# A change to a kernel

A Trainium2 kernel in raw Bass. Each change is traced through the code before it is run; then its result is given, and at the end why.

## The inputs

From the reference program:

~~~python
D_MODEL = 2048
BATCH = 1
SEQ = 128
DEPTH = 1
DEC_BATCH = 1
DEC_SEQ = 512
PAST_LEN = 256
GRID_W = 64
N_HEADS = 16
Q_LORA = 512
KV_LORA = 256
D_NOPE = 128
D_ROPE = 64
D_V = 128
ROPE_FREQS = D_ROPE // 4
ROPE_BASE = 10000.0
Q_BLOCK = 128
GM_WIDTH = 2048
GM_GROUPS = 8
GM_GC = GM_WIDTH // GM_GROUPS
CHUNK = 128
N_EXPERTS = 16
D_FF_EXPERT = D_MODEL // 2
EC_FACTOR = 2
IN_SPLITS = (Q_LORA, KV_LORA, D_ROPE, GM_WIDTH, GM_WIDTH, D_MODEL, D_MODEL)
IN_WIDTH = sum(IN_SPLITS)
EPS = 1e-6
kernel_name = "hybrid_mla_gmlp_ec_diffusion_step"
_drawn_inputs = setup_inputs
def setup_inputs(seed: int = 0) -> dict:
    key = jax.random.key(seed)
    ks = jax.random.split(key, 32)
    f = jnp.float32
    nrm = lambda k, shape, s: jax.random.normal(k, shape, f) * s
    L, D, H = DEPTH, D_MODEL, N_HEADS
    return {
        'x_prompt': nrm(ks[0], (BATCH, SEQ, D), 1.0),
        'x_sample': nrm(ks[1], (DEC_BATCH, DEC_SEQ, D), 1.0),
        'c': nrm(ks[2], (DEC_BATCH, D), 1.0),
        'cache_ckv': nrm(ks[3], (DEC_BATCH, L, PAST_LEN, KV_LORA), 1.0),
        'cache_krope': nrm(ks[4], (DEC_BATCH, L, PAST_LEN, D_ROPE), 1.0),
        'c_ctx': nrm(ks[5], (D,), 1.0),
        'g_attn': 1.0 + nrm(ks[6], (L, D), 0.02),
        'g_ffn': 1.0 + nrm(ks[7], (L, D), 0.02),
        'w_ada': nrm(ks[8], (L, D, 6 * D), 0.5 * D ** -0.5),
        'b_ada': nrm(ks[9], (L, 6 * D), 0.02),
        'w_in': nrm(ks[10], (L, D, IN_WIDTH), D ** -0.5),
        'g_qa': 1.0 + nrm(ks[11], (L, Q_LORA), 0.02),
        'w_qb': nrm(ks[12], (L, Q_LORA, H * (D_NOPE + D_ROPE)), Q_LORA ** -0.5),
        'g_kv': 1.0 + nrm(ks[13], (L, KV_LORA), 0.02),
        'w_uk': nrm(ks[14], (L, KV_LORA, H, D_NOPE), KV_LORA ** -0.5),
        'w_uv': nrm(ks[15], (L, KV_LORA, H, D_V), KV_LORA ** -0.5),
        'w_o_mla': nrm(ks[16], (L, H * D_V, D), (H * D_V) ** -0.5),
        'g_sgu': 1.0 + nrm(ks[17], (L, GM_WIDTH), 0.02),
        'w_s': nrm(ks[18], (L, GM_GROUPS, CHUNK, CHUNK), CHUNK ** -0.5),
        'b_s': 1.0 + nrm(ks[19], (L, GM_GROUPS, CHUNK), 0.02),
        'w_o_gm': nrm(ks[20], (L, GM_WIDTH, D), GM_WIDTH ** -0.5),
        'w_out': nrm(ks[21], (L, D, D), D ** -0.5),
        'w_router': nrm(ks[22], (L, D, N_EXPERTS), D ** -0.5),
        'w_e1': nrm(ks[23], (L, N_EXPERTS, D, D_FF_EXPERT), D ** -0.5),
        'w_e3': nrm(ks[24], (L, N_EXPERTS, D, D_FF_EXPERT), D ** -0.5),
        'w_e2': nrm(ks[25], (L, N_EXPERTS, D_FF_EXPERT, D), D_FF_EXPERT ** -0.5),
        'g_final': 1.0 + nrm(ks[26], (D,), 0.02),
    }
def setup_inputs(seed=0):
    import zlib
    import numpy as np
    out = dict(_drawn_inputs(seed))
    spreads = {}
    factors = {'cache_ckv': 8.0,
     'cache_krope': 8.0,
     'g_attn': 2.893,
     'g_ffn': 8.0,
     'g_qa': 8.0,
     'w_qb': 2.703,
     'g_kv': 2.708,
     'w_uk': 3.105,
     'g_sgu': 8.0,
     'b_s': 8.0,
     'g_final': 2.896}
    for name, (base, spread) in spreads.items():
        noise = np.random.default_rng([zlib.crc32(name.encode()), seed]).standard_normal(out[name].shape)
        drawn = base * np.exp(spread * noise) if base else spread * noise
        out[name] = __import__('jax').numpy.asarray(drawn.astype(out[name].dtype))
    for name, factor in factors.items():
        out[name] = (out[name] * factor).astype(out[name].dtype)
    return out
~~~

## The kernel

This version passes the check below. Parts that the changes do not touch are left out, as marked.

~~~python
from contextlib import ExitStack
import numpy as np
import concourse.bass as bass
from concourse import mybir
ALU = mybir.AluOpType
ACT = mybir.ActivationFunctionType
AX = mybir.AxisListType
F32 = mybir.dt.float32
F32R = mybir.dt.float32r
U32 = mybir.dt.uint32
P = 128
D = 2048
KT = D // P
N_CTX, N_LAT = 128, 512
N_TOK = N_CTX + N_LAT
TT = N_TOK // P
N_PAST = 256
Q_LORA, KV_LORA, D_ROPE = 512, 256, 64
HEADS, D_NOPE, D_V = 16, 128, 128
D_Q = D_NOPE + D_ROPE
ROPE_FREQS = D_ROPE // 4
# ... lines 22 to 24 left out
EXPERTS, D_FF = 16, D // 2
CAP_LAT, CAP_CTX = 2 * N_LAT // EXPERTS, 2 * N_CTX // EXPERTS
SLOTS = CAP_LAT + CAP_CTX
NC = 512
KG = 4
PIECE = KG * NC
EPS = 1e-6
KEYT = (N_TOK + N_PAST) // P
N_KEY = KEYT * P
# ... lines 34 to 41 left out
        self.hi, self.split, self.used = sem(f"{name}_hi"), sem(f"{name}_split"), sem(f"{name}_used")
# ... lines 43 to 46 left out
    def new(self, name, shape, dtype):
        size = 4 * int(np.prod(shape[1:]))
        t = self.nc.alloc_sbuf_tensor_at(name, list(shape), dtype, offset=self.at)
        self.at += (size + 31) // 32 * 32
        assert self.at <= SBUF_TO, (name, self.at)
        return t
def phase_semaphores(ctx, nc, M):
    made = []
    ctx.callback(lambda: M.finished.append(made))
    def sem(name):
        made.append(nc.alloc_semaphore(name))
        return made[-1]
    return sem
def clear_finished(nc, M):
    while M.finished:
        nc.clear_and_free_semaphores(M.finished.pop())
# ... lines 63 to 72 left out
def product(pe, out, x_hi, x_lo, w_hi, w_lo, first, last):
    pe.matmul(out, x_hi, w_hi, start=first, stop=False)
    pe.matmul(out, x_hi, w_lo, start=False, stop=False)
    return pe.matmul(out, x_lo, w_hi, start=False, stop=last)
# ... lines 77 to 81 left out
def dense_piece(pe, st, n, g, wslot, W, x_hi, x_lo, acc, acc_ready, acc_free, evacuated, width=NC):
# ... lines 83 to 99 left out
def phase_front(nc, M, I, W, O):
    m = Map(nc, M.phase_at)
    hT_at = m.at
    M.hT_hi = m.new("hT_hi", [P, KT, N_TOK], F32R)
    M.hT_lo = m.new("hT_lo", [P, KT, N_TOK], F32R)
    M.hT_end = m.at
    half = 4 * (KT // 2) * N_TOK
# ... lines 107 to 115 left out
    M.qk_at = m.at
# ... lines 117 to 133 left out
    M.qaT_hi, M.qaT_lo = (m.new(f"qaT_{h}", [P, KG, N_TOK], F32R) for h in ("hi", "lo"))
    m.at = kr_at
    M.krT_hi, M.krT_lo = (m.new(f"krT_{h}", [P, N_KEY], F32R) for h in ("hi", "lo"))
# ... lines 137 to 142 left out
    M.wv_at = m.at = kr_at + 2 * 4 * N_KEY
# ... lines 144 to 159 left out
    M.hw_raw = [part.new(f"hw_raw{n}", [P, split_width(n) + (0 if n else 2 * HW_V)], F32) for n in range(2)]
    M.hw_hi, M.hw_lo = (part.new(f"hw_{h}", [P, 2, HW_K + HW_N + HW_R], F32R) for h in ("hi", "lo"))
    first = Map(nc, M.phase_at)
    M.third_v = [first.new(f"v_{h}2", [P, KEYT, D_V], F32R) for h in ("hi", "lo")]
    M.ckvT_hi, M.ckvT_lo = (first.new(f"ckvT_{h}", [P, 2, N_KEY], F32R) for h in ("hi", "lo"))
    M.rope_table = Map(nc, W.hi_at + 8 * PIECE).new("rope_cols_sb", [P, 2, N_TOK], F32)
    M.hw_in, M.kv_in, M.tab_in = [M.pool_sem("hw_in0"), M.pool_sem("hw_in1")], M.pool_sem("kv_in"), M.pool_sem("tab_in")
    N_CH = 2 + 4 * D // NC
# ... lines 168 to 171 left out
    ADA2_AT = [n for n in range(2 * KG, KG * N_CH - KG) if n not in (2 * KG + 1, 2 * KG + 3)]
    ADA2_AT = sorted(ADA2_AT + [n for n in range(10 * KG, KG * N_CH) if n % KG == 3 and n != 55][:BLOCKS * KT - len(ADA2_AT)])
# ... lines 174 to 180 stand in the diff
            sem(n) for n in ("ident0", "ident_ok", "pack_in", "c_sil", "c_zero", "c_ok", "one0", "one_ok"))
        x_in = [sem(f"x_in{b}") for b in range(3)]
# ... lines 183 to 188 left out
        acc_ready, acc_free = sem("in_acc_ready"), sem("in_acc_free")
        b_landed, b_acc, b_sum, b_row = [sem("ada2_in0"), sem("ada2_in1")], sem("ada2_acc"), sem("ada2_sum"), sem("ada2_row")
        st_sem = [M.pool_sem(f"in_store{t}") for t in range(TT)]
        b_in, mod_out = M.pool_sem("i_b_in"), M.pool_sem("i_mod_out")
        consts, consts2, past_in = M.pool_sem("qk_consts"), M.pool_sem("gm_consts"), M.pool_sem("past_in")
        ctx_out, gv_in, back_in = M.pool_sem("ctx_out"), M.pool_sem("gv_in"), M.pool_sem("qk_back_in")
        q_out, kv_out = [M.pool_sem(f"q_out{b}") for b in range(3)], [M.pool_sem(f"kv_out{b}") for b in range(2)]
        g_out = [M.pool_sem(f"gm_out{t}") for t in range(TT)]
        M.front_stored = [(st_sem[t], 16 * n_stores(N_CH)) for t in range(TT)] + [(mod_out, 64 * BLOCKS)]
        q_sq, q_var, q_std, q_inv, q_hat, q_tr, q_hi, q_lo = (sem(f"q_{n}") for n in ("sq", "var", "std", "inv", "hat", "tr", "hi", "lo"))
        k_sq, k_var, k_std, k_inv, k_hat, k_tr, k_hi, k_lo = (sem(f"k_{n}") for n in ("sq", "var", "std", "inv", "hat", "tr", "hi", "lo"))
# ... lines 200 to 206 stand in the diff
            return t[:, n % 2, 0:KG * WIDTH[n // KG]]
        def wait_chunk(engine, c, t):
# ... lines 209 to 212 left out
        @block.sync
        def _(sp):
            def load_x(t):
                if t >= 3:
                    sp.wait_ge(x_tr, 4 * (t - 2))
                sp.dma_start(x_row[t % 3][:], x_tile(I, t)).then_inc(x_in[t % 3], 16)
            def load_ada(n):
                if n >= 4:
                    sp.wait_ge(a_used, n - 3)
                sp.dma_start(W.stage[:, n % 4, :], I["w_ada1"][n // A1, n % A1]).then_inc(a_in[n % 4], 16)
# ... lines 223 to 471 left out
        def _(dve):
            def scaled(t):
# ... lines 474 to 642 left out
                if GU <= c < GA and g == 2:
                    gv_norm(c - GU)
# ... lines 645 to 651 stand in the diff
                pe.wait_ge(x_hat, t + 1)
                for q in range(4):
# ... lines 654 to 769 left out
            for c in range(1, N_CH):
                for g in range(KG):
# ... lines 772 to 781 left out
                        if GU < c <= GA and g == 1:
                            gm_turn(c - GU - 1, t)
# ... lines 784 to 789 stand in the diff
    return HW_K + HW_N + (0 if n % 2 else HW_R)
def load_head(sp, M, I, n):
    sp.dma_start(M.hw_raw[n % 2][:], I["w_heads_b" if n % 2 else "w_heads_a"][n // 2]).then_inc(M.hw_in[n % 2], 16)
def phase_heads(nc, M, I, W):
    raw, part_hi, part_lo = M.hw_raw, M.hw_hi, M.hw_lo
# ... lines 795 to 806 left out
    M.x_raw_at = M.phase_at + 4 * (2 * KT + KG) * N_TOK
    M.x_raw = Map(nc, M.x_raw_at).new("xT_raw", [P, 2, KG, N_TOK], F32)
    M.proj_w_in, M.proj_x_in = [M.pool_sem(f"proj_w_in{b}") for b in range(4)], [M.pool_sem(f"proj_x_in{b}") for b in range(2)]
    M.x_hi, M.x_lo = (Map(nc, M.phase_at + 4 * h * KT * N_TOK).new(f"xT_{name}", [P, KT, N_TOK], F32R) for h, name in enumerate(("hi", "lo")))
    M.first_w_lo = Map(nc, M.phase_at + 4 * 2 * KT * N_TOK).new("w_first_lo", [P, PIECE], F32R)
    m = Map(nc, M.phase_at)
    ckvT_hi, ckvT_lo = M.ckvT_hi, M.ckvT_lo
    m.at += 3 * 4 * 2 * N_KEY
    two = lambda name, shape: [[m.new(f"{name}_{h}{b}", shape, F32R) for h in ("hi", "lo")] for b in range(2)]
    qn, kn, v = two("qn", [P, N_TOK]), two("kn", [P, N_KEY]), two("v", [P, KEYT, D_V])
# ... lines 817 to 824 left out
    LT = N_LAT // P
# ... lines 826 to 832 stand in the diff
        rot_part, rot_sum, e_hi, e_lo = sem("rot_part"), sem("rot_sum"), sem("part_hi"), sem("part_lo")
# ... lines 834 to 844 stand in the diff
            return t[:, b, 0:HW_K]
# ... lines 846 to 860 left out
        def own(n):
            return slice(D_ROPE * (n % 2), D_ROPE * (n % 2) + D_ROPE)
        def lat_scores(a, u):
            return pair[(0, 2, 3, 0)[u] if a == HEADS - 1 else 2 + u % 2][:, :, 0:HALF]
        def ctx_scores(a):
            return pair[0 if a == HEADS - 1 else 2][:, 0, HALF:HALF + P]
        def cols(u):
            return slice(2 * (u % 2), 2 * (u % 2) + 1)
        @block.sync
        def _(sp):
            def next_head(n):
                sp.wait_ge(w_lo, n - 1)
                if n % 2 == 0:
# ... lines 874 to 886 stand in the diff
                    for n in range(1, KG):
                        sp.dma_start(W.stage[:, n, :], I["w_o_gm"][0, n]).then_inc(M.proj_w_in[n], 16)
                sp.wait_ge(o_ev, a + 1)
# ... lines 890 to 895 stand in the diff
        def _(act):
            def weights(n):
# ... lines 898 to 904 stand in the diff
                act.wait_ge(raw_in[0], 16 * (j + 1))
                if j:
                    act.wait_ge(pv, 2 * j)
                act.activation(wv[0][:], v_raw(), ACT.Copy).then_inc(wv_hi, 1)
            def evac_qn(n):
                act.wait_ge(pq, n + 1)
                act.activation(qn[n % 2][0][:].rearrange("p (c n) -> p c n", c=2), pair[0][:, :, 0:N_TOK // 2], ACT.Copy).then_inc(e_hi, 1)
            def evac_qr(n):
# ... lines 913 to 919 stand in the diff
                for h in range(2):
                    dst, src = v_halves(n, h)
                    ins = act.activation(dst[0], src, ACT.Copy)
                ins.then_inc(e_hi, 1)
            def exp(a, u):
# ... lines 925 to 927 left out
                act.activation(prob[u % 2][:].rearrange("p (c n) -> p c n", c=2), lat_scores(a, u), ACT.Exp, bias=red[:, 1, cols(u)],
                               scale=SM_SCALE, accum_out=red[:, 2, cols(u)]).then_inc(exp_ok, 1)
            def turn_hi(a, u):
# ... lines 931 to 934 left out
                if u == 0:
                    if a >= 2:
                        act.wait_ge(o_done, a - 1)
                    act.activation(pTc[a % 2][0][:], ctx_scores(a), ACT.Copy)
                act.activation(pT[a % 2][0][:, :, bass.ts(u, P)].rearrange("p (c k) q -> p c k q", c=2),
                               lat_scores(a, u).rearrange("p c (k q) -> p c k q", q=P), ACT.Copy).then_inc(pt_hi, 1)
# ... lines 941 to 950 left out
            def x_hi(k):
# ... lines 952 to 959 left out
            for a in range(LAST):
# ... lines 961 to 976 left out
                turn_hi(a, 2)
# ... lines 978 to 983 stand in the diff
            evac_v(LAST)
            turn_hi(LAST, 0)
            act.wait_ge(M.proj_x_in[0], 16)
            x_hi(0)
            x_hi(1)
            exp(LAST, 2)
            turn_hi(LAST, 1)
            x_hi(2)
            x_hi(3)
            exp(LAST, 3)
            evac_o(LAST - 1)
# ... lines 995 to 1001 stand in the diff
            lo = lambda out, src, hi: dve.tensor_tensor(out, src, hi.bitcast(F32), ALU.subtract)
            def weights(n):
                b = n % 2
                dve.wait_ge(w_hi, n + 1)
                w = slice(0, split_width(n))
                lo(part_lo[:, b, w], raw[b][:, w], part_hi[:, b, w]).then_inc(w_lo, 1)
            def weights_v(j):
                dve.wait_ge(wv_hi, j + 1)
                lo(wv[1][:], v_raw(), wv[0][:]).then_inc(wv_lo, 1)
            def evac_qn(n):
                dve.wait_ge(e_hi, 4 * n + 1 if n else 2)
                lo(qn[n % 2][1][:].rearrange("p (c n) -> p c n", c=2), pair[0][:, :, 0:N_TOK // 2],
                   qn[n % 2][0][:].rearrange("p (c n) -> p c n", c=2)).then_inc(e_lo, 1)
            def rotate(j):
# ... lines 1016 to 1021 left out
                dve.tensor_tensor(dst[:, toks], pair[1][:, j % 2, 0:N_TOK // 2], table[:, 0, toks], ALU.mult).then_inc(rot_part, 1)
# ... lines 1023 to 1040 left out
            def top(a, u):
# ... lines 1042 to 1073 left out
            for a in range(LAST):
# ... lines 1075 to 1083 left out
                top(a, 1)
                turn_lo(a, 0)
                divide(a, 1)
                if a + 2 < HEADS:
                    rotate(a + 2)
                top(a, 2)
# ... lines 1090 to 1093 left out
                top(a, 3)
                turn_lo(a, 2)
# ... lines 1096 to 1101 stand in the diff
            divide(LAST, 0)
            divide(LAST, 1)
            evac_v(LAST)
            turn_lo(LAST, 0)
            top(LAST, 2)
            turn_lo(LAST, 1)
            divide(LAST, 2)
            top(LAST, 3)
# ... lines 1110 to 1123 stand in the diff
        def _(pe):
            def proj_q(n):
                b = n % 2
                pe.wait_ge(w_lo, n + 1)
                pe.wait_ge(e_lo, 4 * n - 1 if n else 1)
                for half in range(2):
                    ins = q_half(pair[0], half, q_part(part_hi, b), q_part(part_lo, b))
                ins.then_inc(pq, 1)
            def proj_rope(j):
                if j >= 2:
                    pe.wait_ge(w_lo, 2 * (j // 2) + 1)
                    pe.wait_ge(e_lo, 4 * (j - 1))
                q_half(pair[1], j % 2, rope_part(part_hi), rope_part(part_lo)).then_inc(pr, 1)
            def q_half(out, half, hi, lo):
                c = bass.ts(half, N_TOK // 2)
                for k in range(KG):
                    ins = product(pe, out[:, half, 0:N_TOK // 2], hi[:, k, :], lo[:, k, :], M.qaT_hi[:, k, c], M.qaT_lo[:, k, c],
                                  k == 0, k == KG - 1)
# ... lines 1142 to 1152 stand in the diff
                        ins = product(pe, pair[0][:, half, 0:N_KEY // 2], k_part(part_hi, b)[:, bass.ts(k, P)],
                                      k_part(part_lo, b)[:, bass.ts(k, P)], ckvT_hi[:, k, c], ckvT_lo[:, k, c],
                                      k == 0, k == 1)
                ins.then_inc(pk, 1)
            def proj_v(n):
                if n:
                    pe.wait_ge(rot_sum, min(n + 2, HEADS))
                if n >= 2:
                    pe.wait_ge(o_ev, n - 1)
                pe.wait_ge(wv_lo, n // 2 + 1)
                for i, t in enumerate(v_tiles(n)):
                    for k in range(2):
                        ins = product(pe, v_bank(n)[:, i // 2, bass.ts(i % 2, 2 * D_V)], ckvT_hi[:, k, bass.ts(t, P)], ckvT_lo[:, k, bass.ts(t, P)],
                                      wv[0][:, k, :], wv[1][:, k, :], k == 0, k == 1)
                ins.then_inc(pv, 1)
            def scores(a, u):
                b = a % 2
                if u == 0:
                    pe.wait_ge(e_lo, 4 * a + 3)
# ... lines 1172 to 1200 left out
            def mix(a):
                b = a % 2
                pe.wait_ge(e_lo, 4 * a + 8 if a + 1 < HEADS else 4 * a + 4)
                pe.wait_ge(pt_lo, tile(a, 3))
                pe.wait_ge(rot_sum, min(a + 4, HEADS))
# ... lines 1206 to 1209 left out
                ins.then_inc(o_done, 1)
            def mix_last():
                a, b = HEADS - 1, (HEADS - 1) % 2
                v_hi, v_lo = v[(a + 1) % 3]
                pe.wait_ge(e_lo, 4 * a + 4)
                pe.wait_ge(pt_lo, tile(a, 2))
                pe.wait_ge(o_ev, a)
                product(pe, pair[1][:, 1, 0:N_CTX], v_hi[:, 0, :], v_lo[:, 0, :], pTc[b][0][:], pTc[b][1][:], True, True)
                for q in (slice(0, N_LAT - P), slice(N_LAT - P, N_LAT)):
                    if q.start:
                        pe.wait_ge(pt_lo, tile(a, 3))
                    out = pair[1][:, 1, N_CTX:N_CTX + P] if q.start else pair[1][:, 0, q]
                    for k in range(LAT_KEYS // P):
# ... lines 1223 to 1229 stand in the diff
            proj_v(0)
            LAST = HEADS - 1
            for a in range(LAST):
# ... lines 1233 to 1238 left out
                if a + 2 < HEADS:
                    proj_rope(a + 2)
                proj_k(a + 1)
# ... lines 1242 to 1244 left out
                    mix(a - 1)
                scores(a, 3)
# ... lines 1247 to 1252 stand in the diff
            proj_v(LAST)
            turn(LAST, 0)
# ... lines 1255 to 1261 left out
def phase_projects(nc, M, I, W):
    m = Map(nc, M.phase_at)
    x_hi, x_lo = M.x_hi, M.x_lo
# ... lines 1265 to 1267 left out
    x_raw = M.x_raw
# ... lines 1269 to 1279 left out
    M.logitT = m.new("logitT", [P, N_TOK], F32)
    M.stats = m.new("r_stats", [P, 4, TT], F32)
    M.softmax = m.new("r_softmax", [P, 4, TT], F32)
    M.logits = m.new("logits", [P, TT, EXPERTS], F32)
    M.part_sum = m.new("part_sum", [P, EXPERTS], F32)
# ... lines 1285 to 1292 left out
    M.xg = [[wide(first_xg[:, i, t, :]) for t in range(TT)] for i in range(2)]
    M.xg.append([wide(third_xg[:, t, :] if t < 4 else more[:, t, :]) for t in range(TT)])
    M.xg.append([wide(last_xg[:, t, :]) for t in range(TT)])
    N_CH = D // NC
    GM, MLA, OUT = range(3)
    XT = {GM: M.obT, MLA: M.oaT, OUT: M.mT}
    WT = {GM: I["w_o_gm"], MLA: I["w_o_mla"], OUT: I["w_out"]}
    PER = KG * N_CH
# ... lines 1301 to 1311 stand in the diff
        turn_out = [M.pool_sem(f"proj_turn_out{b}") for b in range(2)]
        res, tr, tr_ev = sem("res"), sem("tr"), sem("tr_ev")
        w_r_in, shift_in, ones_ok = sem("w_router_in"), sem("shift2_in"), sem("ones_ok")
        gain_in, gain_ok, xg_ok, sq_ok = M.pool_sem("proj_gain_in"), sem("gain2_ok"), sem("xg_ok"), sem("sq_ok")
# ... lines 1316 to 1325 stand in the diff
            return N_CH * s + i
        def wait_acc(engine, s, i, t):
            if t < TT - 1:
                engine.wait_ge(acc_ready, (TT - 1) * chunk(s, i) + t + 1)
            else:
                engine.wait_ge(w_used, KG * (chunk(s, i) + 1))
        def wait_free_group(engine, s, g):
            if s:
                engine.wait_ge(w_used, PER * s - KG + g + 1)
        def x_at(s, g):
            return KG * s + g
        @block.sync
        def _(sp):
            def load_w(n):
                sp.wait_ge(w_split, n - 3)
                sp.dma_start(stage(n), WT[n // PER][(n % PER) // KG, n % KG]).then_inc(w_in[n % 4], 16)
            def load_x(s, g):
                if x_at(s, g) >= 2:
                    sp.wait_ge(x_l, x_at(s, g) - 1)
                if s == MLA and g == 0:
                    for b in range(2):
                        sp.wait_ge(M.o_out[b], 16 * (HEADS // 2))
                if s == OUT:
                    for b in range(2):
# ... lines 1350 to 1356 stand in the diff
                s, r = n // PER, n % PER
# ... lines 1358 to 1371 left out
            for q in range(4):
                sp.wait_ge(w_split, N_PIECES - 3 + q)
                sp.dma_start(W.stage[:, q, :], I["w_e1"][0, q]).then_inc(M.ew_landed[q], 16)
        @block.gpsimd
        def _(pool):
# ... lines 1377 to 1390 left out
                pool.dma_start(g_row, I["g_ffn"][:, bass.ts(i, NC)].to_broadcast((P, NC))).then_inc(gain_in, 16)
# ... lines 1392 to 1397 stand in the diff
            for t in range(TT - 1):
# ... lines 1399 to 1401 left out
            for j in range(4):
# ... lines 1403 to 1408 stand in the diff
                        n = TT * i + t
# ... lines 1410 to 1438 left out
        def _(act):
# ... lines 1440 to 1458 left out
            def last_hi():
                wait_free_group(act, OUT, KG - 1)
                for t in range(TT):
                    n = TT * (N_CH - 1) + t
                    act.wait_ge(tr, n + 1)
                    act.activation(x_hi[:, KT - KG:KT, bass.ts(t, P)], ps[5 + n % 2][:].rearrange("p (j n) -> p j n", j=KG), ACT.Copy).then_inc(x_h, 1)
# ... lines 1465 to 1471 left out
            def xg_turned(i, t):
# ... lines 1473 to 1477 left out
                    dst, src = wide(xg_T), ps[5]
# ... lines 1479 to 1485 stand in the diff
            for n in range(KG, N_PIECES):
# ... lines 1487 to 1506 left out
            act.activation(ones[:, 0:1], M.ident[:, 0:1], ACT.Sqrt)
# ... lines 1508 to 1514 stand in the diff
        def _(dve):
            sub = lambda out, src, hi: dve.tensor_tensor(out, src, hi.bitcast(F32), ALU.subtract)
            def weights(n):
                dve.wait_ge(w_h, n + 1)
                sub(W.lo[:, n % 2, :], stage(n), W.hi[:, n % 2, :]).then_inc(w_split, 1)
            def x_part(s, g):
                dve.wait_ge(x_h, x_at(s, g))
                sub(x_lo[:, KG * g:KG * g + KG, :], x_raw[:, g % 2], x_hi[:, KG * g:KG * g + KG, :]).then_inc(x_l, 1)
            def last_lo():
                for t in range(TT):
                    dve.wait_ge(x_h, 3 * KG - 2 + t + 1)
                    sub(x_lo[:, KT - KG:KT, bass.ts(t, P)], ps[5 + (TT * (N_CH - 1) + t) % 2][:].rearrange("p (j n) -> p j n", j=KG),
                        x_hi[:, KT - KG:KT, bass.ts(t, P)]).then_inc(x_l, 1)
            def gains(i):
                dve.wait_ge(gain_in, 48 * (i + 1))
                for r in range(2):
                    dve.scalar_tensor_tensor(gain[:, r, :], gain[:, r, :], 1.0, g_row, ALU.add, ALU.mult).then_inc(gain_ok, 1)
# ... lines 1532 to 1540 left out
            def shift_products():
# ... lines 1542 to 1544 left out
                for r in range(2):
                    dve.tensor_tensor(shift_w[:, :, r, :], w_rp[:], shift_c[:, r, :].rearrange("p (k e) -> p k e", e=1).to_broadcast((P, KT, EXPERTS)),
                                      ALU.mult).then_inc(shift_mul, 1)
            def last_added(t):
# ... lines 1549 to 1551 left out
                dve.tensor_tensor(M.logitT[:, bass.ts(t, P)], M.logitT[:, bass.ts(t, P)], ps[L_BANK[t]][:, 0:P], ALU.add).then_inc(logit_sum, 1)
            def logit_added(i):
# ... lines 1554 to 1556 left out
                for a, b, src in ((0, P, ps[6][:, 0:P]), (P, N_TOK, ps[7][:])):
                    if i:
                        ins = dve.tensor_tensor(M.logitT[:, a:b], M.logitT[:, a:b], src, ALU.add)
# ... lines 1560 to 1562 left out
            def row_stats():
                dve.wait_ge(sq_ok, TT * N_CH)
                dve.tensor_tensor(squares[:, 0:2, :], squares[:, 0:2, :], squares[:, 2:4, :], ALU.add).then_inc(sum2, 1)
# ... lines 1566 to 1572 stand in the diff
                dve.reciprocal(M.stats[:, 3, :], M.stats[:, 2, :]).then_inc(inv, 1)
                dve.wait_ge(inv, 1)
                dve.wait_ge(logit, TT * N_CH + 1)
                dve.tensor_tensor(M.logits[:], ps[0][:, 0:TT * EXPERTS].rearrange("p (t e) -> p t e", e=EXPERTS), by_tile(M.stats[:, 3, :]), ALU.mult).then_inc(scaled, 1)
# ... lines 1577 to 1584 stand in the diff
                if s == OUT:
                    dve.wait_ge(gate_in, 32 * (i + 1))
                for t in range(TT):
                    wait_acc(dve, s, i, t)
                    dve.wait_ge(side_in[t], 16 * (c + 1 if s == GM else 2 * c + 2 - N_CH if s == MLA else c + 1 + N_CH))
                    if s == OUT:
                        if i + t:
                            dve.wait_ge(res, TT * c + t)
                        dve.tensor_tensor(res_tmp, ps[t][:], gate[:, min(t, 1), :], ALU.mult).then_inc(acc_free, 1)
                        dve.wait_ge(acc_free, TT * c + t + 1)
                        dve.tensor_tensor(side[:, t, :], side[:, t, :], res_tmp, ALU.add).then_inc(res, 1)
# ... lines 1596 to 1599 left out
                    elif s == MLA:
                        dve.tensor_tensor(side[:, t, :], ps[t][:], side[:, t, :], ALU.mult).then_inc(acc_free, 1)
                        dve.wait_ge(acc_free, TT * c + t + 1)
                        dve.tensor_tensor(more[:, t, :], side[:, t, :], more[:, t, :], ALU.add).then_inc(res, 1)
                    else:
# ... lines 1605 to 1612 stand in the diff
            for n in range(KG, N_PIECES):
                weights(n)
# ... lines 1615 to 1647 left out
        @block.tensor
        def _(pe):
            def dense(n, t):
                s, i, g = n // PER, (n % PER) // KG, n % KG
                c = chunk(s, i)
                if t == 0:
                    pe.wait_ge(w_split, n + 1)
                    if i == 0 and n:
# ... lines 1656 to 1663 stand in the diff
                if t == TT - 1:
                    ins.then_inc(w_used, 1)
                elif g == KG - 1:
                    ins.then_inc(acc_ready, 1)
            def turn(i, t):
                n = TT * i + t
                pe.wait_ge(res, TT * chunk(MLA, i) + t + 1)
                if i == N_CH - 1:
                    if t >= 2:
                        pe.wait_ge(x_l, 3 * KG - 1 + t - 1)
# ... lines 1674 to 1750 left out
def phase_experts(nc, M, I, W, O):
    PB, NP = 8, 24
    N0 = 2 * PB
    SEL = 3 * EXPERTS
# ... lines 1755 to 1780 left out
    st, sm, logits = M.stats, M.softmax, M.logits
# ... lines 1782 to 1805 left out
    stage = lambda slot: W.stage[:, slot, :] if slot < 4 else more_stage[slot - 4][:]
# ... lines 1807 to 1809 left out
    with ExitStack() as ctx:
        sem = phase_semaphores(ctx, nc, M)
        pair = [ctx.enter_context(nc.psum_tensor(f"e_ps{b}", [P, 2, NC], F32)) for b in range(4)]
# ... lines 1813 to 1815 left out
        x_tr, x_hi, x_lo, sil_ok, hid_ok, h_tr, h_hi, h_lo, y_ev = (
            sem(f"e_{n}") for n in ("x_tr", "x_hi", "x_lo", "sil_ok", "hid_ok", "h_tr", "h_hi", "h_lo", "y_ev"))
        inv, ex, ex_inv, aff_ok, aff_tr, backs, picked, picks, pick_tr, pick_ok = (
# ... lines 1819 to 1825 left out
        block = ctx.enter_context(nc.Block(no_gpsimd_drain=True))
# ... lines 1827 to 2049 left out
        def _(dve):
            dve.sem_inc(s.split, NS)
            sub = lambda out, src, part: dve.tensor_tensor(out, src, part.bitcast(F32), ALU.subtract)
            def lo(n, j, i):
                slot = j % NS
                w = j % NW if i is None else (N0 + j) % NW
                piece_lo(dve, s, n, W.lo[:, w, :], stage(slot), W.hi[:, w, :])
# ... lines 2057 to 2075 left out
            def out(e, c, n_end):
# ... lines 2077 to 2080 left out
                half = lambda t: t[:, bass.ts(c, D // 2)].rearrange("p (c n) -> p c n", c=2)
# ... lines 2082 to 2133 left out
            lat, ctx, back = slice(0, EXPERTS), slice(EXPERTS, 2 * EXPERTS), slice(2 * EXPERTS, SEL)
# ... lines 2135 to 2238 left out
        def _(pe):
# ... lines 2240 to 2252 left out
            def up(n, q, w, out, t_hi=xT_hi, t_lo=xT_lo):
                pe.wait_ge(s.split, n + 1 + NS)
                for j in range(2):
                    k = 2 * q + j
                    for c in range(2):
                        cols = slice(j * D_FF + c * NC, j * D_FF + (c + 1) * NC)
# ... lines 2259 to 2266 left out
            def last_up(n, w):
                pe.wait_ge(s.split, n + 1 + NS)
                for c in range(2):
                    for j in range(2):
                        k = KT - 2 + j
                        cols = slice(j * D_FF + c * NC, j * D_FF + (c + 1) * NC)
# ... lines 2273 to 2280 left out
            def down(e, n, c, q, w):
# ... lines 2282 to 2284 left out
                for j in range(2):
                    k = 2 * q + j
                    for cc in range(2):
                        cols = slice(j * D // 2 + cc * NC, j * D // 2 + (cc + 1) * NC)
                        ins = product(pe, pair[2 + c][0:SLOTS, cc, :], hT_hi[:, k, :], hT_lo[:, k, :], W.hi[:, w, cols], W.lo[:, w, cols], k == 0, k == HK - 1)
                ins.then_inc(s.used, 1)
            def down_plain(c, q, j):
                pe.wait_ge(s.landed[j % NS], 16 * (N0 // NS + NP // NS * (LAST - 1) + j // NS + 1))
                for jj in range(2):
                    k = 2 * q + jj
                    for cc in range(2):
                        cols = slice(jj * D // 2 + cc * NC, jj * D // 2 + (cc + 1) * NC)
# ... lines 2297 to 2371 left out
def rope_angles():
    t = np.arange(N_LAT)
    inv = 1.0 / (10000.0 ** (np.arange(ROPE_FREQS, dtype=np.float32) / ROPE_FREQS))
    inv = inv.astype(np.float32)
    return np.stack([(t // 64).astype(np.float32)[:, None] * inv, (t % 64).astype(np.float32)[:, None] * inv], 1)
def constants():
# ... lines 2378 to 2384 left out
    return {"rope_rows": np.concatenate([cos, sin], 1),
# ... lines 2386 to 2392 stand in the diff
    M.pool_sem = lambda name: outer.enter_context(nc.semaphore(name))
    keep = Map(nc, SBUF_FROM)
    M.ident = keep.new("ident", [P, P], F32)
    M.c_st = keep.new("c_st", [P, KT, 32], F32)
    W.at = keep.at
    W.stage = keep.new("w_stage", [P, 4, PIECE], F32)
    W.hi_at = keep.at
    W.hi = keep.new("w_hi", [P, 3, PIECE], F32R)
    W.lo_at = keep.at
    W.lo = keep.new("w_lo", [P, 3, PIECE], F32R)
    M.phase_at = keep.at
    dram = lambda name, shape: nc.dram_tensor(name, shape, F32, kind="Internal").ap()
    M.mod = dram("mod", [2, 6 * D])
    M.acts = dram("acts", [N_TOK, 4 * D])
    M.oaT = dram("oaT", [D, N_TOK])
    M.ma = dram("ma", [N_TOK, D])
    M.mT = dram("mT", [D, N_TOK])
    M.xn = dram("xn", [N_TOK, D])
    M.h2 = dram("h2", [N_TOK, D + 16])
    M.obT = dram("obT", [D, N_TOK])
# ... lines 2413 to 2424 stand in the diff
def pieces(w, width):
# ... lines 2426 to 2434 left out
def front_inputs(c, c_ctx, g_attn, w_ada, b_ada):
# ... lines 2436 to 2442 left out
    cols = np.concatenate([cs, by_tile(b[0:D]), by_tile(b[D:2 * D]), by_tile(g)], 1)
# ... lines 2444 to 2460 left out
def kernel(**inputs):
# ... lines 2462 to 2464 left out
    arrays, I, O = {}, {}, {}
# ... lines 2466 to 2469 left out
    w_in = np.asarray(inputs["w_in"])[0]
# ... lines 2471 to 2474 left out
    for name, a in {**rest, **constants(), **front_inputs(**front), **mix_inputs(**mix), **head_weights(**own)}.items():
        a = np.ascontiguousarray(laid_out(name, np.asarray(a)))
        arrays[f"in_{name}"] = a
        I[name] = nc.dram_tensor(f"in_{name}", a.shape, mybir.dt.from_np(a.dtype), kind="ExternalInput").ap()
    for name, shape in _OUTS.items():
        O[name] = nc.dram_tensor(f"out_{name}", shape, F32, kind="ExternalOutput").ap()
# ... lines 2481 to 2483 left out
~~~

## The check

Each version is built for the chip and then run in the instruction-level simulator with its race detector on. The run must end, and the outputs must be finite and agree with the reference within bounds. A version can fail by a data race, a semaphore race, a deadlock, NaN or inf, wrong values, a read of memory that it has not written, or a refusal by the build. The simulator fills memory that was never written with NaN and refuses most reads of bytes that still belong to an earlier tile.

## Change 1, to the kernel above

~~~diff
--- before.py
+++ after.py
@@ -174,7 +174,7 @@
     assert len(ADA2_AT) == BLOCKS * KT
     with ExitStack() as ctx:
         sem = phase_semaphores(ctx, nc, M)
-        ps = [ctx.enter_context(nc.psum_tensor(f"i_ps{b}", [P, NC], F32)) for b in range(8)]
+        ps = [M.pair[b // 2][:, b % 2, :] for b in range(8)]
         def n_stores(c):
             return min(max(c - GV, 0), 4) + max(c - GA, 0)
         ident0, ident_ok, pack_in, c_sil, c_zero, c_ok, one0, one_ok = (
@@ -200,7 +200,8 @@
         rot_part, rot = sem("k_rot_part"), sem("k_rot")
         g_sq, g_sum, g_var, g_std, g_inv, g_hat, g_mm, g_mix, g_tr, g_ev = (
             sem(f"gm_{n}") for n in ("sq", "sum", "var", "std", "inv", "hat", "mm", "mix", "tr", "ev"))
-        hw_h = sem("hw_first_hi")
+        hw_h, hw_l = sem("hw_first_hi"), sem("hw_first_lo")
+        M.first_k = M.pool_sem("proj_first_k")
         clear_finished(nc, M)
         block = ctx.enter_context(nc.Block(no_gpsimd_drain=True))
         def w_piece(t, n):
@@ -645,7 +646,7 @@
             for n in range(2):
                 w = slice(0, split_width(n))
                 dve.wait_ge(hw_h, n + 1)
-                dve.tensor_tensor(M.hw_lo[:, n, w], M.hw_raw[n][:, w], M.hw_hi[:, n, w].bitcast(F32), ALU.subtract)
+                dve.tensor_tensor(M.hw_lo[:, n, w], M.hw_raw[n][:, w], M.hw_hi[:, n, w].bitcast(F32), ALU.subtract).then_inc(hw_l, 1)
         @block.tensor
         def _(pe):
             def turn(t):
@@ -784,6 +785,15 @@
                     for b in range(BLOCKS):
                         if ADA2_AT[KT * b + KT - 1] == KG * c + g:
                             sum_rows(b)
+            pe.wait_ge(hw_l, 1)
+            pe.wait_ge(M.kv_in, 32)
+            pe.wait_ge(acc_free, TT * (N_CH - 1) + 2)
+            for half in range(2):
+                for k in range(2):
+                    cols = slice(half * N_KEY // 2, (half + 1) * N_KEY // 2)
+                    ins = product(pe, ps[half][:, 0:N_KEY // 2], M.hw_hi[:, 0, bass.ts(k, P)], M.hw_lo[:, 0, bass.ts(k, P)],
+                                  M.ckvT_hi[:, k, cols], M.ckvT_lo[:, k, cols], k == 0, k == 1)
+            ins.then_inc(M.first_k, 1)
 HW_K, HW_V = 2 * D_NOPE, 2 * D_V
 HW_N, HW_R = KG * D_NOPE, KG * 2 * D_ROPE
 def split_width(n):
@@ -826,7 +836,7 @@
     HALF = LAT_KEYS // 2
     with ExitStack() as ctx:
         sem = phase_semaphores(ctx, nc, M)
-        pair = [ctx.enter_context(nc.psum_tensor(f"h_ps{b}", [P, 2, NC], F32)) for b in range(4)]
+        pair = M.pair
         raw_in = M.hw_in
         w_hi, w_lo = sem("hw_hi_done"), sem("hw_lo_done")
         pq, pr, pk, pv = (sem(f"proj_{n}") for n in ("q", "rope", "k", "v"))
@@ -834,11 +844,13 @@
         s_done, mx_ok, neg_ok, exp_ok, inv_ok, p_ok, t_done, pt_hi, pt_lo, o_done, o_ev = (
             sem(n) for n in ("s_done", "mx_ok", "neg_ok", "exp_ok", "inv_ok", "p_ok", "t_done", "pt_hi", "pt_lo", "o_done", "o_ev"))
         o_out, tab_in = [M.pool_sem("o_out0"), M.pool_sem("o_out1")], M.tab_in
-        first_x_hi, first_w_hi = sem("first_x_hi"), sem("first_w_hi")
-        M.o_out = o_out
-        kv_in, wv_hi, wv_lo = M.kv_in, sem("w_v_hi_done"), sem("w_v_lo_done")
+        first_x_hi, first_x_lo, cleared = sem("first_x_hi"), sem("first_x_lo"), sem("front_cleared")
+        M.o_out, M.o_done, M.o_ev = o_out, o_done, o_ev
+        wv_hi, wv_lo = sem("w_v_hi_done"), sem("w_v_lo_done")
         clear_finished(nc, M)
-        block = ctx.enter_context(nc.Block(no_gpsimd_drain=True))
+        proj = M.proj_sem = phase_semaphores(M.ctx, nc, M)
+        M.first_x_lo, M.proj_w_hi, M.proj_w_split, M.proj_x_l = first_x_lo, proj("proj_w_hi"), proj("proj_w_split"), proj("proj_x_lo")
+        block = M.block = M.ctx.enter_context(nc.Block(no_gpsimd_drain=True))
         def tile(a, u):
             return LT * a + u + 1
         def k_part(t, b):
@@ -874,13 +886,15 @@
                     sp.wait_ge(wv_lo, n // 2)
                 load_head(sp, M, I, n)
             next_head(2)
+            sp.wait_ge(cleared, 1)
             for a in range(HEADS):
                 if a + 3 < HEADS:
                     next_head(a + 3)
                 if a == HEADS - 3:
                     sp.wait_ge(pq, HEADS)
                     sp.wait_ge(pr, HEADS)
-                    sp.dma_start(M.x_raw[:, 0], M.obT.rearrange("(g j p) n -> g p j n", g=KG, j=KG)[0]).then_inc(M.proj_x_in[0], 16)
+                    for g in range(2):
+                        sp.dma_start(M.x_raw[:, g], M.obT.rearrange("(g j p) n -> g p j n", g=KG, j=KG)[g]).then_inc(M.proj_x_in[g], 16)
                 if a == HEADS - 2:
                     sp.wait_ge(pv, HEADS)
                     sp.dma_start(W.stage[:, 0, :], I["w_o_gm"][0, 0]).then_inc(M.proj_w_in[0], 16)
@@ -890,6 +904,7 @@
                 sp.dma_start(M.oaT[bass.ts(a, D_V), :], o_sb[a % 2][:]).then_inc(o_out[a % 2], 16)
         @block.gpsimd
         def _(pool):
+            pool.sem_inc(cleared, 1)
             for stored, n in M.front_stored:
                 pool.wait_ge(stored, n)
         @block.scalar
@@ -898,7 +913,8 @@
                 b = n % 2
                 act.wait_ge(raw_in[b], 16 * (n // 2 + 1))
                 if n >= 2:
-                    act.wait_ge(pk, n - 1)
+                    if n > 2:
+                        act.wait_ge(pk, n - 2)
                     act.wait_ge(pr, n)
                 act.activation(part_hi[:, b, 0:split_width(n)], raw[b][:, 0:split_width(n)], ACT.Copy).then_inc(w_hi, 1)
             def weights_v(j):
@@ -913,7 +929,7 @@
                 act.wait_ge(rot_sum, 2 * (n // 2) + 2)
                 act.activation(qr[n % 2][own(n), :], rot[n // 2 % 2][own(n), :], ACT.Copy).then_inc(e_hi, 1)
             def evac_kn(n):
-                act.wait_ge(pk, n + 1)
+                act.wait_ge(pk if n else M.first_k, n if n else 1)
                 act.activation(kn[n % 2][0][:].rearrange("p (c n) -> p c n", c=2), pair[0][:, :, 0:N_KEY // 2], ACT.Copy).then_inc(e_hi, 1)
             def evac_v(n):
                 act.wait_ge(pv, n + 1)
@@ -978,6 +994,7 @@
                 exp(a, 3)
                 if a + 2 < HEADS:
                     evac_v(a + 1)
+            act.wait_ge(cleared, 1)
             turn_hi(LAST - 1, 3)
             exp(LAST, 0)
             exp(LAST, 1)
@@ -995,7 +1012,7 @@
             turn_hi(LAST, 2)
             turn_hi(LAST, 3)
             act.wait_ge(M.proj_w_in[0], 16)
-            act.activation(W.hi[:, 0, :], W.stage[:, 0, :], ACT.Copy).then_inc(first_w_hi, 1)
+            act.activation(W.hi[:, 0, :], W.stage[:, 0, :], ACT.Copy).then_inc(M.proj_w_hi, 1)
             evac_o(LAST)
         @block.vector
         def _(dve):
@@ -1096,6 +1113,7 @@
                 divide(a, 3)
                 if a + 2 < HEADS:
                     evac_v(a + 1)
+            dve.wait_ge(cleared, 1)
             top(LAST, 0)
             turn_lo(LAST - 1, 3)
             top(LAST, 1)
@@ -1110,14 +1128,14 @@
             divide(LAST, 3)
             def x_lo(k):
                 dve.wait_ge(first_x_hi, k + 1)
-                lo(M.x_lo[:, k, :], M.x_raw[:, 0, k, :], M.x_hi[:, k, :])
+                lo(M.x_lo[:, k, :], M.x_raw[:, 0, k, :], M.x_hi[:, k, :]).then_inc(first_x_lo if k < KG - 1 else M.proj_x_l, 1)
             x_lo(0)
             turn_lo(LAST, 2)
             turn_lo(LAST, 3)
             x_lo(1)
             dve.wait_ge(o_done, HEADS - 1)
-            dve.wait_ge(first_w_hi, 1)
-            lo(M.first_w_lo[:], W.stage[:, 0, :], W.hi[:, 0, :])
+            dve.wait_ge(M.proj_w_hi, 1)
+            lo(M.first_w_lo[:], W.stage[:, 0, :], W.hi[:, 0, :]).then_inc(M.proj_w_split, 1)
             x_lo(2)
             x_lo(3)
         @block.tensor
@@ -1142,11 +1160,7 @@
                 return ins
             def proj_k(n):
                 b = n % 2
-                if n:
-                    pe.wait_ge(e_lo, 4 * n + 1)
-                else:
-                    pe.wait_ge(w_lo, 1)
-                    pe.wait_ge(kv_in, 32)
+                pe.wait_ge(e_lo, 4 * n + 1)
                 for half in range(2):
                     for k in range(2):
                         c = slice(half * N_KEY // 2, (half + 1) * N_KEY // 2)
@@ -1223,7 +1237,7 @@
                         ins = product(pe, out, v_hi[:, k + 1, :], v_lo[:, k + 1, :], pT[b][0][:, k, q], pT[b][1][:, k, q],
                                       k == 0, k == LAT_KEYS // P - 1)
                     ins.then_inc(o_done, 1)
-            proj_k(0)
+            pe.wait_ge(w_lo, 1)
             proj_rope(0)
             proj_rope(1)
             proj_q(0)
@@ -1247,6 +1261,7 @@
                 turn(a, 2)
                 if a + 2 < HEADS:
                     proj_v(a + 1)
+            pe.wait_ge(cleared, 1)
             scores(LAST, 0)
             turn(LAST - 1, 3)
             scores(LAST, 1)
@@ -1301,11 +1316,10 @@
     N_PIECES = 3 * PER
     M.ew_landed = [M.pool_sem(f"ew_landed{n}") for n in range(8)]
     with ExitStack() as ctx:
-        new = phase_semaphores(ctx, nc, M)
-        sem = lambda n: new(f"proj_{n}")
-        ps = [ctx.enter_context(nc.psum_tensor(f"p_ps{b}", [P, NC], F32)) for b in range(8)]
-        w_in, w_h, w_split, w_used = M.proj_w_in, sem("w_hi"), sem("w_split"), sem("w_used")
-        x_in, x_h, x_l = M.proj_x_in, sem("x_hi"), sem("x_lo")
+        sem = lambda n: M.proj_sem(f"proj_{n}")
+        ps = [M.pair[b // 2][:, b % 2, :] for b in range(8)]
+        w_in, w_h, w_split, w_used = M.proj_w_in, M.proj_w_hi, M.proj_w_split, sem("w_used")
+        x_in, x_h, x_l = M.proj_x_in, sem("x_hi"), M.proj_x_l
         acc_ready, acc_free = sem("acc_ready"), sem("acc_free")
         side_in = [M.pool_sem(f"proj_side_in{t}") for t in range(TT)]
         gate_in, stored = M.pool_sem("proj_gate_in"), [M.pool_sem(f"proj_stored{t}") for t in range(TT)]
@@ -1316,10 +1330,9 @@
         xg_tr, xg_ev, logit, logit_sum = sem("xg_tr"), sem("xg_ev"), sem("logit"), sem("logit_sum")
         shift_mul, shift_sum, shift_ok = sem("shift_mul"), sem("shift_sum"), sem("shift_ok")
         part_zero, part_ok = sem("part_sum_zero"), sem("part_sum_ok")
-        sum2, var, std, inv, scaled, top = (sem(f"r_{n}") for n in ("sum2", "var", "std", "inv", "scaled", "top"))
+        sum2, std, inv, scaled = (sem(f"r_{n}") for n in ("sum2", "std", "inv", "scaled"))
         M.xn_stored, M.h2_stored = stored, [M.pool_sem(f"proj_h2_stored{i}") for i in range(D // NC)]
-        clear_finished(nc, M)
-        block = ctx.enter_context(nc.Block(no_gpsimd_drain=True))
+        block = M.block
         stage = lambda n: W.stage[:, n % 4, :]
         L_BANK = (6, 7, 5, 6, 7)
         def chunk(s, i):
@@ -1350,7 +1363,7 @@
                         sp.wait_ge(turn_out[b], 16 * ((TT * (g + 1) + 1 - b) // 2))
                 src = XT[s].rearrange("(g j p) n -> g p j n", g=KG, j=KG)[g]
                 sp.dma_start(x_raw[:, g % 2], src).then_inc(x_in[g % 2], 16)
-            for g in range(1, KG):
+            for g in range(2, KG):
                 load_x(GM, g)
             for n in range(KG, N_PIECES):
                 load_w(n)
@@ -1392,6 +1405,7 @@
             def store_row(i, t):
                 pool.wait_ge(xg_ok, TT * i + t + 1)
                 pool.dma_start(M.h2[bass.ts(t, P), bass.ts(i, NC)].rearrange("p (j n) -> p j n", j=KG), M.xg[i][t]).then_inc(M.h2_stored[i], 16)
+            pool.wait_ge(M.o_done, HEADS + 1)
             pool.memset(ones[:], 1.0).then_inc(ones_ok, 1)
             load(GM, 0, TT - 1)
             pool.wait_ge(w_used, 1)
@@ -1403,6 +1417,8 @@
                 pool.tensor_copy(M.part_sum[32 * j:32 * j + EXPERTS, :], M.ident[32 * j:32 * j + EXPERTS, 32 * j:32 * j + EXPERTS]).then_inc(part_ok, 1)
             for c in range(3 * N_CH):
                 s, i = c // N_CH, c % N_CH
+                if c == N_CH:
+                    clear_finished(nc, M)
                 for t in range(TT):
                     pool.wait_ge(res, TT * c + t + 1)
                     if s == MLA and i < N_CH - 1:
@@ -1479,7 +1495,6 @@
                 else:
                     dst, src = by_j(last_T, t), ps[t]
                 act.activation(dst, wide(src[:]), ACT.Copy).then_inc(xg_ev, 1)
-            act.sem_inc(w_h, 1)
             for g in range(1, KG):
                 weights(g)
                 x_part(GM, g)
@@ -1508,7 +1523,7 @@
             for t in range(TT):
                 square(N_CH - 1, t)
                 xg_turned(N_CH - 1, t)
-            act.wait_ge(var, 1)
+            act.wait_ge(sum2, 3)
             act.activation(M.stats[:, 2, :], M.stats[:, 1, :], ACT.Sqrt).then_inc(std, 1)
             act.activation(ones[:, 1:2], M.ident[:, 0:1], ACT.Exp)
         @block.vector
@@ -1566,7 +1581,7 @@
                 dve.wait_ge(sum2, 1)
                 dve.tensor_tensor(M.stats[:, 0, :], squares[:, 0, :], squares[:, 1, :], ALU.add).then_inc(sum2, 1)
                 dve.wait_ge(sum2, 2)
-                dve.tensor_scalar(M.stats[:, 1, :], M.stats[:, 0, :], 1.0 / D, EPS, ALU.mult, ALU.add).then_inc(var, 1)
+                dve.tensor_scalar(M.stats[:, 1, :], M.stats[:, 0, :], 1.0 / D, EPS, ALU.mult, ALU.add).then_inc(sum2, 1)
             def softmax_begun():
                 by_tile = lambda c: c.rearrange("p (t e) -> p t e", e=1).to_broadcast((P, TT, EXPERTS))
                 dve.wait_ge(std, 1)
@@ -1577,8 +1592,8 @@
                 dve.wait_ge(scaled, 1)
                 dve.tensor_tensor(M.logits[:], M.logits[:], shift_logit[:], ALU.add).then_inc(scaled, 1)
                 dve.wait_ge(scaled, 2)
-                dve.tensor_reduce(M.softmax[:, 0, :], M.logits[:], AX.X, ALU.max).then_inc(top, 1)
-                dve.wait_ge(top, 1)
+                dve.tensor_reduce(M.softmax[:, 0, :], M.logits[:], AX.X, ALU.max).then_inc(scaled, 1)
+                dve.wait_ge(scaled, 3)
                 dve.tensor_tensor(M.logits[:], M.logits[:], by_tile(M.softmax[:, 0, :]), ALU.subtract)
             def combine(s, i):
                 c = chunk(s, i)
@@ -1605,8 +1620,6 @@
                         dve.tensor_tensor(side[:, t, :], ps[t][:], side[:, t, :], ALU.mult).then_inc(acc_free, 1)
                         dve.wait_ge(acc_free, TT * c + t + 1)
                         dve.sem_inc(res, 1)
-            dve.sem_inc(w_split, 1)
-            dve.sem_inc(x_l, 1)
             for g in range(1, KG):
                 weights(g)
                 x_part(GM, g)
@@ -1656,8 +1669,12 @@
                         pe.wait_ge(x_l, x_at(s, g) + 1 if (s, g) != (OUT, KG - 1) else 3 * KG - 1 + TT)
                 if g == 0 and c:
                     pe.wait_ge(acc_free, TT * (c - 1) + t + 1)
+                if n == 0 and t == 2:
+                    pe.wait_ge(M.o_ev, HEADS)
                 for j in range(KG):
                     k = KG * g + j
+                    if n == 0 and t == 0:
+                        pe.wait_ge(*((M.first_x_lo, j + 1) if j < KG - 1 else (x_l, 1)))
                     w_lo = W.lo[:, n % 2, :] if n else M.first_w_lo[:]
                     ins = product(pe, ps[t][:], x_hi[:, k, bass.ts(t, P)], x_lo[:, k, bass.ts(t, P)],
                                   W.hi[:, n % 2, bass.ts(j, NC)], w_lo[:, bass.ts(j, NC)], k == 0, k == KT - 1)
@@ -2386,7 +2403,7 @@
             "rope_cols": np.concatenate([cos, cos, turned, turned], 1).reshape(N_TOK, 2, P).transpose(2, 1, 0).reshape(P, 2 * N_TOK)}
 def halves_first(a):
     return a.reshape(*a.shape[:-1], 2, 2, ROPE_FREQS).swapaxes(-2, -3).reshape(a.shape)
-def build(nc, I, O, phases=99):
+def build(nc, I, O):
     outer = ExitStack()
     M, W = Names(), Names()
     M.finished = []
@@ -2413,12 +2430,13 @@
     rounded = lambda name, shape: nc.dram_tensor(name, shape, F32R, kind="Internal").ap()
     M.qaT_hi_d, M.qaT_lo_d = (rounded(f"qaT_{h}_d", [TT, P, KG * P]) for h in ("hi", "lo"))
     M.kvT_hi_d, M.kvT_lo_d = (rounded(f"kvT_{h}_d", [P, 3, N_KEY]) for h in ("hi", "lo"))
-    todo = [lambda: phase_front(nc, M, I, W, O),
-            lambda: phase_heads(nc, M, I, W),
-            lambda: phase_projects(nc, M, I, W),
-            lambda: phase_experts(nc, M, I, W, O)]
-    for phase in todo[:phases]:
-        phase()
+    with ExitStack() as banks:
+        M.pair = [banks.enter_context(nc.psum_tensor(f"ps{b}", [P, 2, NC], F32)) for b in range(4)]
+        phase_front(nc, M, I, W, O)
+        M.ctx = banks.enter_context(ExitStack())
+        phase_heads(nc, M, I, W)
+        phase_projects(nc, M, I, W)
+    phase_experts(nc, M, I, W, O)
     clear_finished(nc, M)
     nc.all_engine_barrier()
     outer.close()
~~~

### Trace

1. Hunks in order.
- Front `ps` becomes views of `M.pair` (8 banks).
- New semaphores `hw_l` and `M.first_k`; `hw_l` is incremented on each `M.hw_lo` write.
- The front PE stream ends with head 0's key projection into `ps[0]`, `ps[1]`.
- Heads takes `M.pair` and drops its local `kv_in` and `first_w_hi`. It adds `first_x_lo`, `cleared`, and the early `proj_w_hi`, `proj_w_split`, `proj_x_lo`. Its block is kept open in `M.ctx`.
- SP loads `x_raw` slots 0 and 1; SP, ACT, DVE and PE wait on `cleared`.
- `pk` counts from head 1; `x_lo` and `first_w_lo` now increment.
- Projects reuses the block and the banks. `load_x` starts at g=2, Pool waits `o_done` 17, and the clear moves to `c == N_CH`. Three `sem_inc` go, and `var` and `top` fold into `sum2` and `scaled`.
- PE gets waits on `o_ev`, `first_x_lo` and `x_l` in piece 0.
- `build` opens four [128,2,512] fp32 PSUM tensors around three phases.

2. PSUM space. Each pair is 2 x 2 KiB, so four use all eight banks. Front, heads and projects allocate no other PSUM in the printed lines. `banks` closes before `phase_experts`, which takes its own four pairs. `M.pair[b // 2][:, b % 2, :]` is a [128,512] view, so `ps[t][:]` and the `rearrange` calls keep their shapes.

3. Does the new front matmul read finished operands? `M.hw_lo[:, 0]` is written by DVE with `.then_inc(hw_l, 1)`, after `dve.wait_ge(hw_h, 1)`, so both hi and lo are ready at `hw_l` 1. `ckvT` is covered by `pe.wait_ge(M.kv_in, 32)`, the wait that stood in `proj_k(0)`. The DMA issuing it is in left-out lines; the heads SP stream shows no such load, and PE's tail is last, so earlier dense work cannot wait on it. The outputs have 448 columns, inside a bank.

4. Are banks 0 and 1 free there? N_CH = 18, TT = 5, so the wait is `acc_free` 87: tiles 0 and 1 of chunk 17 evacuated, in the form `TT * (c - 1) + t + 1` that projects also uses. What else the front does with banks 0 and 1 at its end is left out. With five accumulators at 0..4, banks 5..7 are left.

5. Count of `pk`. `proj_k(n)` for n = 1..15 brings it to n. `evac_kn(0)` waits `M.first_k` 1, `evac_kn(1)` waits `pk` 1, `evac_kn(15)` waits 15. `weights(n)` overwrites the slot of head n-2: n=3 waits `pk` 1, n=15 waits 13, each meaning `proj_k(n-2)` ended. For n=2 no `pk` wait remains; is head 0's read covered? `act.wait_ge(pr, 2)` covers it: both rope matmuls follow the front matmul on PE, and the Trainium skill's tensor-engine page says matmuls complete in program order.

6. Waits removed with `proj_k(0)`: `w_lo` 1 returns as `pe.wait_ge(w_lo, 1)` before `proj_rope(0)`, and `kv_in` moved to the front on the same engine, so `proj_v(0)` is still after it. `proj_q(0)` waits `e_lo` 1, which follows the key evacuation out of `pair[0]`.

7. Semaphore ids. `proj_w_hi`, `proj_w_split` and `proj_x_lo` are allocated after `clear_finished`, so they may reuse front ids whose clear could still be running. Can an increment come before it? `pool.sem_inc(cleared, 1)` follows the clear if that is emitted on Pool, as the design implies; ACT, DVE, PE and SP wait on `cleared` before their first use of any such id. Heads' own semaphores are allocated before the clear and get other ids. Pool-allocated ones in projects are used after the same waits.

8. Heads runs into projects without a barrier: PE piece 0. t=0,1 write banks 0 and 1, last read as `lat_scores(15, 0)` and `(15, 3)` by `turn_hi` and `turn_lo`. `mix_last` waited for `pt_lo` `tile(15, 3)` = 64, so both reads ended. t=2,3 write `pair[1]`, which `evac_o(LAST)` reads; `pe.wait_ge(M.o_ev, HEADS)` stands at t=2. t=4 writes `pair[2]`, read last for u=1, earlier than `tile(15, 3)`.

9. Operands of piece 0. `w_split` 1 follows `first_w_lo`; j=0..2 wait `first_x_lo` 1..3, and j=3 waits `x_l` 1, raised by `x_lo(3)`. Counts then match: `w_h`, `w_split` and `x_l` each hold 1, as the removed `sem_inc` lines gave. DVE's `o_done` 15 and ACT's `proj_w_in[0]` come from earlier work, so no cycle appears.

10. `x_raw` slot 1. It spans 102400..112640 past `phase_at` and is now written at a=13, after `pq` 16 and `pr` 16. Those waits close all reads of `qaT_hi` and `qaT_lo`, which are 10240 bytes each, exactly the two slots' sizes. The address of `qaT` is in left-out lines. If slot 1 touched `krT`, `scores` would still read it; the printed lines do not show that. `proj_x_in[1]` reaches 16 once, and `load_x(GM, 2)` waits `x_l` 1 before refilling slot 0.

11. SBUF overlays in projects. ACT's first new writes follow `evac_o(LAST)`, which consumes the last mix. DVE `weights(1)` waits `w_h` 2, thus follows ACT. Pool waits `o_done`: 15 heads plus two increments in `mix_last` = 17 = HEADS+1. Could Pool's loads hit `o_sb`, still written by `evac_o` and read by the store? The store was in flight across the old boundary too, so Pool's early loads already had to avoid `o_sb`. Reads of `M.acts` sit on Pool behind `M.front_stored`; the issuers of the shift loads are left out.

12. Clear at `c == N_CH`. Pool has seen `res` 20. DVE's combines depend on PE, ACT and SP work of chunk 3, all later than those engines' heads waits, including PE's `M.o_ev` and `M.first_x_lo` in piece 0. Project ids are on `M.ctx`'s callback, not yet in `M.finished`. No clear races a wait there.

13. `sum2` runs 1, 2, 3 on DVE; ACT's `sum2` 3 means the variance. `scaled` 3 means the maximum. Both match.

14. Two decorations per engine on one `Block` rest on builder behaviour that is not shown, and the Trainium skill does not say. Forecast: no fault is found in the printed lines. The riskiest access is the early load of `x_raw` slot 1, closed by `sp.wait_ge(pq, HEADS)` and `sp.wait_ge(pr, HEADS)`; next is bank reuse at the open boundary, closed by `mix_last` and `M.o_ev`. A pass is expected, with a data race the likeliest alternative.

Verdict before the run: it passes the check (chance of passing: 75 in 100).

### Result

The version passed the check. It also gave the right result on a Trainium2 chip.

## Why change 1 passed

A near version read memory that it had not written, or went out of bounds:

~~~text
RuntimeError: Attempt to read data for psum tensor h_ps0 (id: 9) accessed memory that's potentially conflicting with
  - i_ps0 (line 177, 
~~~

From that version to this one:

~~~diff
--- before.py
+++ after.py
@@ -175,5 +175,5 @@
     with ExitStack() as ctx:
         sem = phase_semaphores(ctx, nc, M)
-        ps = [ctx.enter_context(nc.psum_tensor(f"i_ps{b}", [P, NC], F32)) for b in range(8)]
+        ps = [M.pair[b // 2][:, b % 2, :] for b in range(8)]
         def n_stores(c):
             return min(max(c - GV, 0), 4) + max(c - GA, 0)
@@ -2431,8 +2431,8 @@
     M.qaT_hi_d, M.qaT_lo_d = (rounded(f"qaT_{h}_d", [TT, P, KG * P]) for h in ("hi", "lo"))
     M.kvT_hi_d, M.kvT_lo_d = (rounded(f"kvT_{h}_d", [P, 3, N_KEY]) for h in ("hi", "lo"))
-    phase_front(nc, M, I, W, O)
-    with ExitStack() as ctx:
-        M.pair = [ctx.enter_context(nc.psum_tensor(f"h_ps{b}", [P, 2, NC], F32)) for b in range(4)]
-        M.ctx = ctx
+    with ExitStack() as banks:
+        M.pair = [banks.enter_context(nc.psum_tensor(f"ps{b}", [P, 2, NC], F32)) for b in range(4)]
+        phase_front(nc, M, I, W, O)
+        M.ctx = banks.enter_context(ExitStack())
         phase_heads(nc, M, I, W)
         phase_projects(nc, M, I, W)
~~~

The easiest break is the hand-over of head 0's keys. The front's PE tail now writes `product(pe, ps[half][:, 0:N_KEY // 2], ...)`, and the next phase reads those bytes in `evac_kn(0)` through `pair[0][:, :, 0:N_KEY // 2]`.

Order is kept by `act.wait_ge(pk if n else M.first_k, n if n else 1)`, and `pe.wait_ge(acc_free, TT * (N_CH - 1) + 2)` waits for banks 0 and 1 to be evacuated before the write. Ordering alone was not enough for the checker. In the near version the front wrote through `i_ps{b}`, while heads read through a fresh `h_ps{b}`. The read of `h_ps0` was refused as conflicting with `i_ps0`; likely it is this first key evacuation.

The rule comes from the message and the stated check: most reads of bytes that belong to an earlier tensor through another one are refused. Here `ps = [M.pair[b // 2][:, b % 2, :] for b in range(8)]` makes the front's banks views of `M.pair`. `build` opens `M.pair` before `phase_front` and closes it after `phase_projects`, so writer and reader share one tensor.

The trace in hindsight. The forecast was right. Step 2 touched what decided it, since it placed the front's `ps` as views of `M.pair`. Steps 4 and 5 concern order, which the diff to the near version does not change: step 4 recounts as 5 x 17 + 2 = 87, and step 5 tied `evac_kn(0)` to `M.first_k`. Steps 8 to 10 recount too: 64, and 102400 to 112640.

The trace checked shapes and waits but never asked whether the reader's tensor was the writer's, the point the near version failed on. Its choice of `x_raw` slot 1 as riskiest was a different place.

Steps 3, 4, 7, 10, 11 and 14 leaned on left-out lines or builder behaviour. The pass shows only that the checker found no fault from the `qaT` address, the clear's engine or the reused `Block`; it does not show what that address or that engine is.

To carry over. When a matmul is moved into an earlier phase and its PSUM result is read in the next, check that both phases address the banks through one tensor that stays open across the boundary, besides checking the semaphore between them.
